# A change to a kernel

A Trainium2 kernel in raw Bass. Each change is traced through the code before it is run; then its result is given, and at the end why.

## The inputs

From the reference program:

~~~python
D_MODEL = 1024
BATCH = 1
SEQ = 512
DEPTH = 1
GRID_W = 64
CTX_LEN = 256
MLA_HEADS = 8
QK_NOPE = 64
QK_ROPE = 32
QK_DIM = QK_NOPE + QK_ROPE
V_DIM = 64
Q_LORA = 384
KV_LORA = 256
ROPE_THETA = 10000.0
Q_BLOCK = 128
F_GROUPS = 4
F_GROUP_DIM = 128
D_F = F_GROUPS * F_GROUP_DIM
OFF_Q = 0
OFF_KV = OFF_Q + Q_LORA
OFF_KPE = OFF_KV + KV_LORA
OFF_F = OFF_KPE + QK_ROPE
OFF_GA = OFF_F + D_F
OFF_GB = OFF_GA + D_MODEL
N_IN = OFF_GB + D_MODEL
N_EXPERTS = 16
D_EXPERT = 512
CAPACITY_FACTOR = 2
EPS = 1e-6
LRU_HEADS = 16
LRU_HEAD_DIM = 64
D_LRU = LRU_HEADS * LRU_HEAD_DIM
SC_GROUPS = 8
SC_GROUP_DIM = 64
D_SC = SC_GROUPS * SC_GROUP_DIM
D_MIX = D_LRU + D_SC
D_IN = 2 * D_LRU + 3 * D_SC
LRU_CONV_WIDTH = 4
SC_CONV_WIDTH = 3
RG_C = 8.0
D_FF = 3 * D_MODEL
FFN_CONV_WIDTH = 3
_drawn_inputs = setup_inputs
def setup_inputs(seed=0):
    out = dict(first_inputs(seed))
    for name, value in second_inputs(seed + 1).items():
        if name != "x":
            out[name + "_2"] = value
    return out
def setup_inputs(seed=0):
    import zlib
    import numpy as np
    out = dict(_drawn_inputs(seed))
    spreads = {}
    factors = {'ctx': 5.746,
     'c_ctx': 4.001,
     'b_mod': 3.425,
     'norm1_g': 8.0,
     'q_a_norm_g': 8.0,
     'kv_a_norm_g': 8.0,
     'w_q_up': 3.367,
     'q_norm_g': 8.0,
     'k_norm_g': 8.0,
     'norm2_g': 7.982,
     'norm1_g_2': 3.651,
     'lru_ba_2': 64.0,
     'lru_bx_2': 64.0,
     'norm2_g_2': 22.408,
     'final_g_2': 7.484,
     'lru_conv_b_2': 8.0}
    for name, (base, spread) in spreads.items():
        noise = np.random.default_rng([zlib.crc32(name.encode()), seed]).standard_normal(out[name].shape)
        drawn = base * np.exp(spread * noise) if base else spread * noise
        out[name] = __import__('jax').numpy.asarray(drawn.astype(out[name].dtype))
    for name, factor in factors.items():
        out[name] = (out[name] * factor).astype(out[name].dtype)
    return out
~~~

## The kernel

This version passes the check below. Parts that the changes do not touch are left out, as marked.

~~~python
import concourse.bass as bass
from concourse import mybir
from contextlib import ExitStack
F32 = mybir.dt.float32
F32R = mybir.dt.float32r
I32 = mybir.dt.int32
U32 = mybir.dt.uint32
ALU = mybir.AluOpType
ACT = mybir.ActivationFunctionType
AX = mybir.AxisListType
P = 128
T = 512
TC = 256
TK = T + TC
D = 1024
KD = D // P
EPS = 1e-6
# ... lines 18 to 25 left out
TT = T // P
KT = TK // P
# ... lines 28 to 49 left out
HH = H // 2
QW = HH * QK
# ... lines 52 to 82 left out
        self.bank, self.freed, self.prev = [], [], []
# ... lines 84 to 206 left out
SUM_BANKS = (7, 6)
# ... lines 208 to 210 left out
def make_plan():
# ... lines 212 to 214 left out
    p.add("ssq_x", by=("rcol_done", 1), bank=5)
# ... lines 216 to 221 left out
    p.add("ssq_cc", by=("rcol_done", 2), bank=7)
# ... lines 223 to 231 left out
    for g in range(NF):
        p.add("f", g, by=("lo_done", SPLITS["f", g] + 1), split=blocks(s1, S1_F + g * 8 * B, 8 if g < NF - 1 else 12))
        if g == 1:
            p.add("kr", by=("kr_done", 1), bank=6)
            p.add("ssq_c", by=("rcol_done", 3), bank=7)
# ... lines 237 to 255 left out
    def four_o(j, bank=None):
# ... lines 257 to 394 left out
def build(nc, stream, cols_d, x_d, ctx_d, router_d, wab_d, rope_t_d, dftc_d, ident_d, iota_d, xt_d, out):
    with ExitStack() as ctx:
# ... lines 397 to 418 left out
        eps, csil = part(24, 1), part(32, 16)
# ... lines 420 to 422 left out
        ny, rcol, kpe_s = part(136, 10), part(146, 10), part(156, KT)
        shift_r = part(168, NE)
        r2 = part(212, 10)
        root = part(208, TT)
# ... lines 427 to 500 left out
        xg = at("xg", R + 32, [P, 2, D])
        ids = at("ids", R + 126.5 + 192 / 256, [P, PAIRS], U32)
        h2t = at("h2t", R + 56, [P, TT, D])
# ... lines 504 to 506 left out
        ye_hi = at("ye_hi", R + 72, [P, D], F32R)
        ye_lo = at("ye_lo", R + 76, [P, D], F32R)
# ... lines 509 to 549 left out
        y_out = at("y_out", R + 16, [P, TT, D])
# ... lines 551 to 556 left out
        psum = nc.alloc_psum_tensor("psum", [P, 8, T], F32)
        first_pre = psum[:, PLAN.bank[TILE["rows", 0]], :]
# ... lines 559 to 592 left out
        cols_done = sem("cols_done")
# ... lines 594 to 610 left out
        rcol_done = sem("rcol_done")
# ... lines 612 to 643 left out
        root_done = sem("root_done")
# ... lines 645 to 653 left out
        freeing = {"act": freed_act, "dve": freed_dve, "lo_done": lo_done, "resid_done": resid_done,
# ... lines 655 to 657 left out
                   "rcol_done": rcol_done, "lru_b_done": lru_b_done, "gcol_done": gcol_done}
# ... lines 659 to 661 left out
        def bank(*name):
            return psum[:, PLAN.bank[TILE[name]], :]
# ... lines 664 to 800 left out
        def _(pe):
            mm = nc.tensor.matmul
            seen = [0]
            def open_tile(*name):
# ... lines 805 to 808 left out
                return psum[:, PLAN.bank[t], :]
# ... lines 810 to 827 left out
            def done(ins):
                ins.then_inc(tile_full, 1)
# ... lines 830 to 856 left out
            def idle_products(n, bank):
                for _ in range(n):
                    mm(psum[:, bank, 0:P], ones[:], ones[:], start=True, stop=True)
            def columns(o, at, src, tiles, rows=P, start=True, stop=True):
                for t in range(tiles):
                    last = mm(o[:, at + t:at + t + 1], src[:, t * P:(t + 1) * P], one[0:rows, :],
                              start=start and t == 0, stop=stop, skip_group_check=True)
                return last
            def broadcast(o, at, tiles, rows=P):
                for t in range(tiles):
                    last = mm(o[0:rows, t * P:(t + 1) * P], rcol[:, at + t:at + t + 1].to_broadcast([P, rows]), ident[:],
# ... lines 868 to 870 left out
            def wait_rcol():
                rcols[0] += 1
                pe.wait_ge(rcol_done, rcols[0])
            def row_sums(o, src, j):
                return mm(o[32 * (j % 4):32 * (j % 4) + 32, :], ones[:, 0:32], src[:, j, :], start=j < 4, stop=j >= 4)
            def sum_columns(name, rows_name, src, tiles):
                o = open_tile(name)
                pe.wait_ge(freed_act, PLAN.freed_count(TILE[rows_name]))
                for t in range(tiles):
                    last = mm(o[:, t:t + 1], src[:, t * P:(t + 1) * P], col("sel"), start=True, stop=True)
# ... lines 881 to 961 left out
            def latent_columns(k):
                o = psum[:, PLAN.bank[TILE["ssq_c"]], :]
                if k == 0:
                    pe.wait_ge(latent_sums, 4)
                for t in range(2 * k, min(2 * k + 2, TT + KT)):
                    src, at_ = (sq_q, t) if t < TT else (sq_kv, t - TT)
                    last = mm(o[:, t:t + 1], src[:, 0, at_ * P:(at_ + 1) * P], one, start=t == 0, stop=True,
# ... lines 969 to 1080 left out
            def pv_pair(h, k):
# ... lines 1082 to 1084 left out
                for s in range(2):
                    last = mm(psum[s * VD:s * VD + VD, 6 + h % 2, :], v[:, k + s, h * VD:h * VD + VD], probs[k + s][:],
# ... lines 1087 to 1120 left out
                if h + 1 < H - 1:
                    max_row(h + 1)
                if h + 2 < H:
                    head_t(h + 2)
            prob_sums(H // 2 - 1)
            att_x = lambda k: (att_hi[:, k, :], att_lo[:, k, :])
            project_two([open_tile("attn_o", j) for j in range(4)],
                        lambda i, k: weights(SPLIT0["wo"], (i * 4 + k) * B, B), att_x, SPLITS["attn", 0], 4)
            for j in range(4, KD):
                done(project(open_tile("attn_o", j), SPLIT0["wo"], j * 4 * B, B, range(4), att_x))
            added = [0]
            def acc_columns(acc):
                added[0] += KD - 2
                pe.wait_ge(sq_added, added[0])
                columns(psum[:, 7, :], 0, acc[:], TT, stop=False)
            def last_columns(norm, buf, slots):
                pe.wait_ge(sq_done, SQ0 + (norm + 1) * KD)
                columns(psum[:, 7, :], 0, buf[:, (KD - 2) % slots, :], TT, start=False).then_inc(cols_done, 1)
            def group_squares(b):
                for i in range(4):
                    pe.wait_ge(sq_done, SQ0 + KD + 4 * b + i + 1)
                    last = mm(psum[32 * i:32 * i + 32, 6, :], ones[:, 0:32], sq_8[:, 4 * b + i, :], start=b == 0, stop=b == 1)
                last.then_inc(group_summed, 1)
            def group_columns():
                pe.wait_ge(rows_copied, 2)
                for t in range(TT):
                    last = mm(psum[:, 7, t:t + 1], sum_rows[:, t * P:(t + 1) * P], col("sel"), start=True, stop=True)
                last.then_inc(cols_done, 1)
            def rstd_rows():
                wait_rcol()
                broadcast(psum[:, 6, :], 0, TT).then_inc(bc_full, 1)
            merged_x = lambda k: (m_hi[:, k, :], m_lo[:, k, :])
            project_two((open_tile("merged", 0), open_tile("merged", 1)),
                        lambda i, k: weights(SPLIT0["w_out"], (i * 8 + k) * B, B), merged_x, SPLITS["m", 0])
            lgr = open_tile("lg_rows")
            pe.wait_ge(router_g_done, 1)
            def logit_rows(b):
                pe.wait_ge(resid_done, KD + 4 * b + 4)
                for i in range(4):
                    last = mm(lgr[32 * i:32 * i + 32, :], router_g[:, 4 * b + i, :], x1[:, 4 * b + i, :],
                              start=b == 0, stop=b == 1)
                return last
            def x_tok(t, half):
                o = open_tile("x_tok", t, half)
                for k in range(4):
                    last = nc.tensor.transpose(o[:, k * P:(k + 1) * P], x1[:, half * 4 + k, t * P:(t + 1) * P], ident[:])
                done(last)
            for j in range(2, KD):
                done(project(open_tile("merged", j), SPLIT0["w_out"], j * 8 * B, B, ks, merged_x))
                if j == 5:
# ... lines 1171 to 1179 stand in the diff
                last = mm(o[:, t * NE:(t + 1) * NE], lg_sb[:, t * P:(t + 1) * P], col("sel", 0, NE), start=True, stop=True)
            done(last)
            for t, half in X_TOK[2:4]:
                x_tok(t, half)
            o = open_tile("aff_t")
            pe.wait_ge(aff_done, 1)
            for t in range(TT):
                last = nc.tensor.transpose(o[0:NE, t * P:(t + 1) * P], aff[:, t, :], ident[:])
            done(last)
            for t, half in X_TOK[4:]:
                x_tok(t, half)
            o = open_tile("work_t")
            idle_products(38, 6)
            pe.wait_ge(work_done, 1)
            for t in range(TT):
                last = nc.tensor.transpose(o[:, t * NE:(t + 1) * NE], work[:, t * P:(t + 1) * P], ident[0:NE, 0:NE])
            done(last)
            pe.wait_ge(freed_act, PLAN.freed_count(TILE["x_tok", TT - 1, 1]))
            idle_products(1, 0)
            o = open_tile("ranks")
            pe.wait_ge(tri_done, 1)
            pe.wait_ge(freed_dve, PLAN.freed_count(TILE["work_t"]))
            mm(o[:, 0:TT * NE], tri[:], chosen_t[:].rearrange("p t e -> p (t e)"), start=True, stop=False)
            for t in range(1, TT):
                last = mm(o[:, t * NE:TT * NE].rearrange("p (t e) -> p t e", e=NE), ones_r[:],
                          chosen_t[:, t - 1:t, :].to_broadcast([P, TT - t, NE]), start=False, stop=t == TT - 1)
            done(last)
            def token_ids(i):
                o = open_tile("ids", i)
                n = 2 if i < OWN_GATES else 6
                if n == 6:
                    pe.wait_ge(affs_done, 1)
                for t in range(TT):
                    pe.wait_ge(picks_done, TT * i + t + 1)
                    last = mm(o[:, 0:n], pick_tok[:, i % 4, t, :], tok_affs[:, t, i, 0:n], start=t == 0, stop=t == TT - 1)
                done(last)
            def dispatch(i, u):
                o = open_tile("xe", i, u)
                pe.wait_ge(gathered[i % 2], 16 * (i // 2 + 1))
                for k in range(4):
                    last = nc.tensor.transpose(o[:, k * P:(k + 1) * P], xg[:, i % 2, (4 * u + k) * P:(4 * u + k + 1) * P],
                                               ident[:])
                done(last)
            def gate_values(i):
                o = open_tile("gates", i)
                pe.wait_ge(affs_done, 1)
                for t in range(TT):
                    last = mm(o[:, 0:4], pick_tok[:, i % 4, t, :], tok_affs[:, t, i, 2:6], start=t == 0, stop=t == TT - 1)
                done(last)
            def onehot(i):
# ... lines 1230 to 1375 left out
            def quarter(q, behind=lambda t: None, last_half=None):
# ... lines 1377 to 1385 left out
                project_two((psum[:, 0, :], psum[:, 1, :]), lambda i, k: ww((i * KD + k) * B), bx, SPLITS["g2", 0])
                behind(1)
                for t in range(2, FFN_TILES):
                    if t == 2 * FQ:
                        bank_free(q, t)
                        bank_free(q, t + 1)
                        for k in range(FQ):
                            pe.wait_ge(lo_done, q * FQ + SPLITS["ff", 0, k] + 1)
                            for i in range(2):
                                last = mm3(psum[:, (t + i) % 5, :], ww((2 * FQ * KD + i * FQ + k) * B),
# ... lines 1396 to 1401 left out
                    if t == FFN_TILES - 1 and last_half is not None:
                        for s in range(2):
                            if s == 0:
                                bank_free(q, t)
                            for k in range(FQ):
                                tok = slice(s * FH, s * FH + FH)
                                last = mm3(psum[:, LAST_BANKS[s], 0:FH], ww((2 * FQ * KD + (KD - 1) * FQ + k) * B),
# ... lines 1409 to 1414 left out
                    o = psum[:, t % 5, :]
# ... lines 1416 to 1434 left out
            def token_tile(n):
                t, half = Y_TILES[n]
                o = psum[:, Y_BANKS[n], :]
# ... lines 1438 to 1453 left out
            def half_columns(s):
                tok = slice(s * FH, s * FH + FH)
                o = psum[:, SUM_BANKS[s], :]
                columns(o, 0, sq_acc3[:, tok], 2, stop=False)
                pe.wait_ge(sq_done, SQ0 + 4 * KD + s)
                columns(o, 0, sq_last[:, (KD - 2) % 4, tok], 2, start=False).then_inc(cols_done, 1)
# ... lines 1460 to 1475 left out
        def _(act):
# ... lines 1477 to 1493 left out
            def hi(dst, src, **kw):
                A(dst, src, ACT.Identity if "bias" in kw else ACT.Copy, **kw).then_inc(hi_done, 1)
            pres = [0]
            def hi_of_pre(dst, src, **kw):
                pres[0] += 1
                act.wait_ge(pre_done, pres[0])
                hi(dst, src, **kw)
# ... lines 1501 to 1512 left out
            def h_hi_part(j):
                hi_of_pre(h_hi[:, j, :], first_pre if j == 0 else pre[:, j % 2, :], bias=mod[:, j, 0:1])
# ... lines 1515 to 1535 left out
            for j in range(KD):
                hi_of_pre(hc_hi[:, j, :], pre[:, j % 2, 0:TC], bias=mod[:, j, 1:2])
# ... lines 1538 to 1540 left out
            def square(dst, src):
                A(dst, src, ACT.Square).then_inc(sq_done, 1)
            for j in range(QL):
                o = take("cq", j)
                square(sq_q[:, j, :], o)
                hi(cq_hi[:, j, :], o, scale=col("q_a_norm_g", j))
            for j in range(KL):
# ... lines 1548 to 1551 left out
                hi(ckv_hi[:, j, 0:T], o, scale=col("kv_a_norm_g", j))
# ... lines 1553 to 1555 left out
            for j in range(KL):
                hi(ckv_hi[:, j, T:TK], o[:, j * TC:(j + 1) * TC], scale=col("kv_a_norm_g", j))
# ... lines 1558 to 1594 left out
            for t in range(KT):
                A(v[:, t, :], take("v", t), ACT.Copy, scale=rcol[:, TT + t:TT + t + 1]).then_inc(freed_act, 1)
            def gain(name):
                return cols[0:QK, COLS[name]:COLS[name] + 1]
            def head_hi(h, part):
                if part == 0:
                    hi(q_hi[h % 2][0:QK, :], take("qT", h)[0:QK, :], scale=gain("q_gain"))
                elif part == 1:
                    hi(k_hi[h % 2][0:QK, 0:T], take("kT", h, 0)[0:QK, :], scale=gain("k_gain"))
                else:
                    hi(k_hi[h % 2][0:QK, T:TK], take("kT", h, 1)[0:QK, 0:TC], scale=gain("k_gain"))
            def max_row(h):
                A(q_hi[h % 2][QK:QK + 1, :], take("mx_row", h)[0:1, :], ACT.Copy, scale=-1.0).then_inc(freed_act, 1)
            def output(h):
                act.wait_ge(o_full, h + 1)
                r0 = (h % 2) * VD
                A(att[r0:r0 + VD, h // 2, :], psum[VD - r0:2 * VD - r0, 6 + h % 2, :], ACT.Copy).then_inc(o_raw, 1)
# ... lines 1612 to 1621 left out
            nc.scalar.preload_act_table(ACT.Exp)
            max_row(0)
            for h in range(H):
                if h + 1 < H:
                    head_hi(h + 1, 0)
                    head_hi(h + 1, 1)
                if h == 0:
                    head_hi(1, 2)
                for k in range(KT):
                    o = take("sT", h, k)
                    if h >= 1:
                        act.wait_ge(psum_done, (KT - 1) * (h - 1) + max(k, 1))
                    A(probs[k][:], o, ACT.Exp, scale=QK ** -0.5).then_inc(freed_act, 1)
                    if k == 0 and 1 <= h < H - 1:
                        head_hi(h + 1, 2)
                    if k == 1 and h >= 1:
                        output(h - 1)
                    if k == 2 and h >= 2 and h % 2 == 0:
                        output_sums(h // 2 - 1)
                    if h == H - 1 and k >= 3:
                        act.wait_ge(att_done, k - 2)
                        hi(att_hi[:, k - 3, :], att[:, k - 3, :])
                if h + 1 < H:
                    max_row(h + 1)
            output(H - 1)
            output_sums(H // 2 - 1)
            act.wait_ge(att_done, 4)
            act.dma_start(x1[:], x_d).then_inc(x_again, 16)
            hi(att_hi[:, 3, :], att[:, 3, :])
            for j in range(KD):
                split_weights(TILE["attn_o", j])
                if j >= 1:
                    hi_of_pre(m_hi[:, j - 1, :], m_tmp[:, (j - 1) % 2, :])
            hi_of_pre(m_hi[:, KD - 1, :], m_tmp[:, (KD - 1) % 2, :])
            added = [0]
            def residual_squares(names, buf, base, slots=2, part=None, acc=None):
                for j in range(KD):
                    if names is not None:
                        split_weights(TILE[names + (j,)])
                    act.wait_ge(resid_done, base + j + 1)
                    if part is not None:
                        hi(b_hi[:, j, :], x1[:, j, :], scale=col(part, j))
                    if acc is None:
                        dst = buf[:, j, :]
                    elif j == 0:
                        dst = acc[:]
                    else:
                        if j > slots:
                            act.wait_ge(sq_added, added[0] + j - slots)
                        dst = buf[:, (j - 1) % slots, :]
                    A(dst, x1[:, j, :], ACT.Square).then_inc(sq_done, 1)
                if acc is not None:
# ... lines 1674 to 1681 stand in the diff
            A(sp_z, sp_z, ACT.Exp, scale=-1.0).then_inc(act_seq, 1)
            for t, half in X_TOK:
                o = take("x_tok", t, half)
                w = slice(half * T, half * T + T)
                A(h2t[:, t, w], o, ACT.Copy, scale=rcol[:, t:t + 1]).then_inc(freed_act, 1)
            def dispatched(i, u):
                o = take("xe", i, u)
                for j in range(4):
                    k = 4 * u + j
                    ins = A(xe[:, i % 2, k, :], o[:, j * P:(j + 1) * P], ACT.Identity, bias=mod[:, 3 * KD + k, 0:1],
                            scale=a2[:, k:k + 1])
                ins.then_inc(freed_act, 1)
            nc.scalar.preload_act_table(ACT.Silu)
            for u in range(2):
                dispatched(0, u)
            for i in range(PAIRS):
                full(act, "gate_e", i)
                if i == 0:
                    act.wait_ge(slots_done, 1)
                if i >= 1:
                    act.wait_ge(act_done, i)
                A(gate_s[:], bank("gate_e", i), ACT.Silu).then_inc(silu_e, 1)
                if i + 1 < PAIRS:
                    dispatched(i + 1, 0)
                    dispatched(i + 1, 1)
                act.wait_ge(gcol_done, GATE_COLUMNS.index(i) + 1)
                for half in range(2):
                    split_weights(TILE["ye", i, half])
                    full(act, "ye", i, half)
                    hi(ye_hi[:, half * T:half * T + T], bank("ye", i, half), scale=gcol[:, i:i + 1])
            act.dma_start(wab[:], wab_d).then_inc(wab_in, 16)
            def next_part(j):
                act.wait_ge(resid_done, RES2 - KD + j + 1)
                hi(b_hi[:, j, :], x1[:, j, :], scale=col("norm1_g_2", j))
            def next_square(j):
                A(sq_8[:, j, :], x1[:, j, :], ACT.Square).then_inc(sq_done, 1)
            next_part(0)
            split_weights(TILE["combine", PAIRS - 1, 1])
            for j in range(1, 4):
                next_part(j)
            for j in range(4, KD):
                next_square(j - 4)
                next_part(j)
            for j in range(4, KD):
                next_square(j)
            split_weights(TILE["combine", PAIRS - 1, KD - 1] + 1)
            act.wait_ge(group_summed, 2)
            A(sum_rows[:], psum[:, 6, :], ACT.Copy).then_inc(rows_copied, 1)
            def lru_gates(j):
                A(lru_a[:, j, :], take("lru_r", j), ACT.Sigmoid, bias=col("lru_ba_2", j)).then_inc(freed_act, 1)
                o = take("lru_i", j)
                for s in range(2):
                    a, b = slice(s * HD, s * HD + HD), slice((1 - s) * HD, (1 - s) * HD + HD)
                    ins = A(lru_b[a, j, :], o[b, :], ACT.Sigmoid, bias=cols[a, COLS["lru_bx_2"] + j:COLS["lru_bx_2"] + j + 1])
                ins.then_inc(lru_i_done, 1)
                act.wait_ge(freed_act, PLAN.freed_count(TILE["lru_r", j]))
                A(lru_v[:, j, :], lru_a[:, j, :], ACT.Tanh, scale=c8[:, j:j + 1]).then_inc(av_done, 1)
            def lru_decay():
                for j in range(LRU):
                    A(lru_a[:, j, :], lru_a[:, j, :], ACT.Exp, scale=nc8[:, j:j + 1]).then_inc(act_seq, 1)
# ... lines 1742 to 1746 left out
                for j in range(LRU):
                    A(lru_v[:, j, :], lru_v[:, j, :], ACT.Sqrt).then_inc(mult_done, 1)
# ... lines 1749 to 1775 left out
            nc.scalar.preload_act_table(ACT.Gelu_apprx_tanh)
# ... lines 1777 to 1779 left out
            for q in range(QUARTERS):
                for i in range(FQ):
                    g = q * FQ + i
                    for half, name, acc in ((0, "ff_g", acc_g), (1, "ff_u", acc_u)):
# ... lines 1784 to 1789 left out
                        A(acc[:, g % 2, :], o, ACT.Copy, scale=wcol).then_inc(acc_done, 1)
# ... lines 1791 to 1798 left out
            nc.scalar.preload_act_table(ACT.Sqrt)
            for j in range(KD - 1):
# ... lines 1801 to 1804 left out
                A(x_gain[:, j, :], x1[:, j, :], ACT.Copy, scale=col("final_g_2", j)).then_inc(x_gain_done, 1)
# ... lines 1806 to 1811 left out
            def square_root(s):
                act.wait_ge(cols_done, 4 + s)
                A(root[:, 2 * s:2 * s + 2], psum[:, SUM_BANKS[s], 0:2], ACT.Sqrt, scale=1.0 / D, bias=eps)\
                    .then_inc(root_done, 1)
            def first_half(t):
                act.wait_ge(rcol_done, 7 + t // 2)
                act.wait_ge(y_full, (1, 2, 5, 6)[t])
                A(y_out[:, t, 0:T], psum[:, Y_BANKS[2 * t], :], ACT.Copy, scale=rcol[:, t:t + 1]).then_inc(y_act, 1)
# ... lines 1820 to 1828 left out
        def _(dve):
            V = nc.vector
            n = [0]
            def link(ins):
                n[0] += 1
                ins.then_inc(dve_seq, 1)
                dve.wait_ge(dve_seq, n[0])
            def pre_(ins):
                ins.then_inc(pre_done, 1)
            def lo(dst, src, hi_part, *name):
                dve.wait_ge(hi_done, SPLITS[name] + 1)
                return V.tensor_tensor(dst, src, hi_part.bitcast(F32), ALU.subtract)
# ... lines 1841 to 1845 left out
            V.memset(eps, EPS).then_inc(z_done, 1)
# ... lines 1847 to 1857 left out
            def modulation_b(c):
# ... lines 1859 to 1865 left out
                acc = psum[:, 7, c % 2 * 2 * B:(c % 2 + 1) * 2 * B].rearrange("p (m c) -> p m c", m=2)
# ... lines 1867 to 1873 left out
            def inverse_norms(src, n, groups):
                v_, t, y = src[:, 32:32 + n], src[:, 48:48 + n], ny[:, 0:n]
                for a, m, scale in groups:
                    link(V.tensor_scalar(v_[:, a:a + m], src[:, a:a + m], scale, EPS, ALU.mult, ALU.add))
                newton(v_, t, y, rcol[:, 0:n]).then_inc(rcol_done, 1)
            def newton(v_, t, y, r):
                link(V.tensor_scalar(t.bitcast(I32), v_.bitcast(I32), 1, None, ALU.logical_shift_right))
                link(V.tensor_scalar(y.bitcast(I32), t.bitcast(I32), -1.0, float(0x5F3759DF), ALU.mult, ALU.add))
                for i in range(3):
                    link(V.scalar_tensor_tensor(out=t, in0=v_, scalar=-0.5, in1=y, op0=ALU.mult, op1=ALU.mult))
# ... lines 1884 to 1893 left out
            def mk0(src, a, r, w):
                def f(j):
# ... lines 1896 to 1899 left out
                    dst = first_pre if w == "h" and j == 0 else pre[:, j % 2, 0:src.shape[2]]
                    return V.scalar_tensor_tensor(out=dst, in0=src[:, j, :], scalar=a[:, j:j + 1],
                                                  in1=r, op0=ALU.mult, op1=ALU.mult)
                return f
            def lo0(dst, hi_t, i, w, width):
                def f(j):
                    dve.wait_ge(hi_done, SPLITS[w, j] + 1)
                    src = first_pre if w == "h" and j == 0 else pre[:, j % 2, 0:width]
                    return V.scalar_tensor_tensor(out=dst[:, j, :], in0=src, scalar=mod[:, j, i:i + 1],
# ... lines 1909 to 1913 left out
            inverse_norms(take("ssq_x"), 4, [(0, 4, 1.0 / D)])
# ... lines 1915 to 1920 left out
            inverse_norms(take("ssq_cc"), 2, [(0, 2, 1.0 / D)])
# ... lines 1922 to 1924 left out
            def latent_lo(dst, src, hi_part, gain, *name):
                dve.wait_ge(hi_done, SPLITS[name] + 1)
                V.scalar_tensor_tensor(out=dst, in0=src, scalar=gain, in1=hi_part.bitcast(F32), op0=ALU.mult,
                                       op1=ALU.subtract).then_inc(lo_done, 1)
            sums = [0]
            def latent_sum(dst, src, squares):
                dve.wait_ge(sq_done, 5 + squares)
                V.tensor_tensor(dst, dst, src, ALU.add).then_inc(latent_sums, 1)
# ... lines 1933 to 1954 left out
            def rotary_keys():
# ... lines 1956 to 1965 left out
                src, sin = view(k_raw[:, 0:TT, :]), view(rope_k[:, TT:2 * TT, :])
                for t in range(TT):
                    ins = V.tensor_tensor(k_sw[:, t, :, :, :], src[:, t, :, ::-1, :], sin[:, t, :, :, :], ALU.mult)
# ... lines 1969 to 1977 left out
            dve.wait_ge(rcol_done, 3)
            V.tensor_tensor(r2, rcol, rcol, ALU.mult)
# ... lines 1980 to 1996 left out
            def q_sums(half):
                v_ = bank("uq", half, 0)[:, QW:QW + TT * HH]
                for t in range(TT):
# ... lines 2000 to 2003 left out
                    ins = V.tensor_reduce(v_[:, t * HH:(t + 1) * HH], sqs_q[:, n % 2, :].rearrange("p (h d) -> p h d", h=HH),
# ... lines 2005 to 2008 left out
                link(V.tensor_tensor(v_.rearrange("p (t h) -> p t h", h=HH), v_.rearrange("p (t h) -> p t h", h=HH),
                                     rows_of(r2), ALU.mult))
                link(V.tensor_scalar(v_, v_, 1.0 / QK, EPS, ALU.mult, ALU.add))
                link(newton(v_, bank("uq", half, 0)[:, QW + 32:QW + 32 + TT * HH], qk_y[:, 0:TT * HH],
                            r_q[:, half, :, :].rearrange("p t h -> p (t h)")))
                link(V.tensor_tensor(r_q[:, half, :, :], r_q[:, half, :, :], rows_of(rcol), ALU.mult))
# ... lines 2015 to 2065 left out
            link(V.tensor_scalar(ks_v[:], ks_v[:], 1.0 / QK, EPS, ALU.mult, ALU.add))
# ... lines 2067 to 2069 left out
            link(V.tensor_tensor(r_nope, r_k[:], rcol[:, TT:TT + KT].unsqueeze(2).to_broadcast([P, KT, H]), ALU.mult))
# ... lines 2071 to 2096 left out
            def head_output(h):
                dve.wait_ge(o_raw, h + 1)
                r0 = (h % 2) * VD
                V.tensor_tensor(att[r0:r0 + VD, h // 2, :], psum[r0:r0 + VD, 6 + h % 2, :], att[r0:r0 + VD, h // 2, :],
                                ALU.add).then_inc(o_sum, 1)
            def pair_output(j, s):
# ... lines 2103 to 2106 left out
                link(V.reciprocal(r[:], r[:]))
# ... lines 2108 to 2112 left out
            head_lo(0)
            four_gate(5)
            maxima(0, gate_behind)
            four_gate(7)
            free(V.tensor_copy(shift_r, take("shift_r")[:, 0:NE]))
            for h in range(H):
                if h + 1 < H:
                    head_lo(h + 1)
                    maxima(h + 1)
                if h >= 1:
                    head_output(h - 1)
                if h >= 2:
                    pair_output(h // 2 - 1, h % 2)
            for j in range(3):
                lo(att_lo[:, j, :], att[:, j, :], att_hi[:, j, :], "attn", j).then_inc(lo_done, 1)
            head_output(H - 1)
            for s in range(2):
                pair_output(H // 2 - 1, s)
            lo(att_lo[:, 3, :], att[:, 3, :], att_hi[:, 3, :], "attn", 3).then_inc(lo_done, 1)
            link(V.scalar_tensor_tensor(out=a2, in0=mod[:, 4 * KD:5 * KD, 0], scalar=1.0, in1=col("norm2_g", 0, KD),
                                        op0=ALU.add, op1=ALU.mult))
            link(V.memset(router_g[:], 0.0))
            V.tensor_tensor(router_g[:, :, 0:NE], router[:], a2.unsqueeze(2).to_broadcast([P, KD, NE]), ALU.mult).then_inc(router_g_done, 1)
            for j in range(KD + 1):
                if j < KD:
                    o = take("attn_o", j)
                    if j >= 2:
                        dve.wait_ge(lo_done, SPLITS["m", j - 2] + 1)
                    free(V.tensor_tensor(m_tmp[:, j % 2, :], o, ga[:, j, :], ALU.mult))
                    dve.wait_ge(freed_dve, PLAN.freed_count(TILE["attn_o", j]))
                    pre_(V.tensor_tensor(m_tmp[:, j % 2, :], m_tmp[:, j % 2, :], gbf[:, j, :], ALU.add))
                if j >= 1:
                    lo(m_lo[:, j - 1, :], m_tmp[:, (j - 1) % 2, :], m_hi[:, j - 1, :], "m", j - 1).then_inc(lo_done, 1)
            def residual(j, name, base, scale=None):
                o = take(*name)
                if scale is None:
                    ins = V.tensor_tensor(x1[:, j, :], o, x1[:, j, :], ALU.add)
                else:
                    ins = V.scalar_tensor_tensor(out=x1[:, j, :], in0=o, scalar=scale, in1=x1[:, j, :],
                                                 op0=ALU.mult, op1=ALU.add)
                ins.then_inc(resid_done, 1)
            nrms, added = [0], [0]
            def add_square(norm, j, acc, buf, slots):
                if not 1 <= j < KD - 1:
                    return
                dve.wait_ge(sq_done, SQ0 + norm * KD + j + 1)
                V.tensor_tensor(acc[:], acc[:], buf[:, (j - 1) % slots, :], ALU.add).then_inc(sq_added, 1)
                added[0] += 1
                dve.wait_ge(sq_added, added[0])
            def inverse():
# ... lines 2163 to 2168 stand in the diff
            def rstd_kept():
                link(V.tensor_copy(rstd_s[:], rstd_rows()))
                return rstd_s[:]
            def low_part(part, k, gain):
                dve.wait_ge(hi_done, SPLITS[part, k] + 1)
                V.scalar_tensor_tensor(out=b_lo[:, k, :], in0=x1[:, k, :], scalar=col(gain, k),
                                       in1=b_hi[:, k, :].bitcast(F32), op0=ALU.mult, op1=ALU.subtract)\
                    .then_inc(lo_done, 1)
            def next_residual(j):
                residual(j, ("combine", PAIRS - 1, j), RES2 - KD, mod[:, 5 * KD + j, 0:1])
            def next_low(k):
                low_part("g", k, "norm1_g_2")
            def residual_parts(name, base, gain, part, scale_of, summed=lambda k: None):
                for j in range(KD + 1):
                    if j < KD:
                        residual(j, name + (j,), base, scale_of(j))
                    if j >= 1:
                        low_part(part, j - 1, gain)
                        summed(j - 1)
            lam = col("lru_lambda_2", 0, LRU)
            link(V.tensor_scalar(sp_s, lam, -1.0, None, ALU.mult))
            V.tensor_tensor(sp_z, lam, sp_s, ALU.max).then_inc(sp_done, 1)
            dve.wait_ge(x_again, 16)
            V.memset(ones_row[:], 1.0)
            V.tensor_copy(ones_r[:], ones[:])
            V.tensor_copy(tok_affs[:, :, :, 0:2], col("tok", 0, 2 * TT).rearrange("p (t c) -> p t c", c=2).unsqueeze(2)
                          .to_broadcast([P, TT, PAIRS, 2]))
            V.memset(slots_r[:].bitcast(F32), 0.0)
            V.memset(pair_r[:].bitcast(F32), 0.0)
            V.tensor_tensor_scan(tri[:], ones[:], ident[:], 0.0, ALU.mult, ALU.add).then_inc(tri_done, 1)
# ... lines 2199 to 2205 stand in the diff
            link(V.tensor_tensor(aff[:], aff[:], shift_r.unsqueeze(1).to_broadcast([P, TT, NE]), ALU.add))
            link(V.tensor_reduce(aff_m[:], aff[:], AX.X, ALU.max))
            V.tensor_tensor(aff[:], aff[:], aff_m[:].unsqueeze(2).to_broadcast([P, TT, NE]), ALU.subtract).then_inc(logit_max, 1)
            dve.wait_ge(aff_exp, 1)
            link(V.tensor_reduce(aff_s[:], aff[:], AX.X, ALU.add))
            link(V.reciprocal(aff_s[:], aff_s[:]))
            V.tensor_tensor(aff[:], aff[:], aff_s[:].unsqueeze(2).to_broadcast([P, TT, NE]), ALU.mult).then_inc(aff_done, 1)
            o = take("aff_t")[0:NE, :]
            for r in range(CAP // 8):
                src = o if r == 0 else work[:]
                link(V.max(top8[:], src))
                ins = V.match_replace(out=work[:], in_to_replace=top8[:], in_values=src, imm_value=-1.0)
                if r == 0:
                    free(ins)
                    dve.wait_ge(freed_dve, PLAN.freed_count(TILE["aff_t"]))
                elif r < CAP // 8 - 1:
                    link(ins)
                else:
                    ins.then_inc(work_done, 1)
            free(V.tensor_scalar(chosen_t[:].rearrange("p t e -> p (t e)"), take("work_t")[:, 0:TT * NE], 0.0, None, ALU.is_lt))
            dve.wait_ge(freed_dve, PLAN.freed_count(TILE["work_t"]))
            free(V.tensor_tensor(slots_tok[:].rearrange("p t e -> p (t e)"), take("ranks")[:, 0:TT * NE],
                                 chosen_t[:].bitcast(F32).rearrange("p t e -> p (t e)"), ALU.mult))
            dve.wait_ge(freed_dve, PLAN.freed_count(TILE["ranks"]))
            def picks(i):
                if i >= 4:
                    full(dve, "gates" if i - 4 < OWN_GATES else "ids", i - 4)
                for t in range(TT):
                    V.tensor_tensor(pick_tok[:, i % 4, t, :].rearrange("p (e c) -> p e c", e=2),
                                    slots_tok[:, t, 2 * i:2 * i + 2].unsqueeze(2).to_broadcast([P, 2, CAP]),
                                    iota[:].unsqueeze(1).to_broadcast([P, 2, CAP]), ALU.is_equal).then_inc(picks_done, 1)
            def combined(i, j):
                residual(j, ("combine", i, j), 0, mod[:, 5 * KD + j, 0:1])
            def token_ids(i):
                o = take("ids", i)
                if i >= OWN_GATES:
                    gate_columns(i, o[:, 2:6])
                V.tensor_copy(ids[:, i:i + 1], o[:, 0:1]).then_inc(ids_done, 1)
            def gate_columns(i, o):
                V.tensor_reduce(gcol[0:CAP, i:i + 1], o[0:CAP, 0:2], AX.X, ALU.add)
                V.tensor_reduce(gcol[CAP:P, i:i + 1], o[CAP:P, 2:4], AX.X, ALU.add).then_inc(gcol_done, 1)
            def places(i):
                if i < OWN_GATES:
                    gate_columns(i, take("gates", i))
                free(V.tensor_scalar(place[:, i % 2, :], take("onehot", i), col("slot"), None, ALU.is_equal))
            picks(0)
            token_ids(0)
            picks(1)
            token_ids(1)
            dve.wait_ge(work_done, 1)
# ... lines 2256 to 2277 left out
            link(V.reciprocal(sp_s2, sp_s2))
# ... lines 2279 to 2325 left out
            inverse()
# ... lines 2327 to 2382 left out
                link(V.tensor_tensor_scan(lru_v[:, j, :], lru_a[:, j, :], lru_b[:, j, :], 0.0, ALU.mult, ALU.add))
            for j in range(LRU + 1):
                if j < LRU:
                    o = take("lru_gate", j)
                    V.tensor_tensor(o, o, rstd, ALU.mult).then_inc(gl_in, 1)
                if j >= 1:
                    k = j - 1
                    o = bank("lru_gate", k)
                    dve.wait_ge(gl_done, k + 1)
                    pre_(V.tensor_tensor(o, o, lru_v[:, k, :], ALU.mult))
                    lo(ylru_lo[:, k, :], o, ylru_hi[:, k, :], "y_lru", k).then_inc(lo_done, 1)
            residual_parts(("mix_o",), RES2, "norm2_g_2", "g2", lambda j: None,
                           lambda k: add_square(2, k, sq_acc2, sq_2, 4))
            inverse()
            rstd = rstd_kept()
            cw = COLS["ffn_conv_w_2"]
            for q in range(QUARTERS):
                for i in range(FQ + 1):
                    if i < FQ:
                        g = q * FQ + i
                        for half, name, acc in ((0, "ff_g", acc_g), (1, "ff_u", acc_u)):
                            tap = lambda k: cols[:, cw + half * 3 * FF + k * FF + g:cw + half * 3 * FF + k * FF + g + 1]
                            o = take(name, q, i)
                            V.tensor_tensor(o, o, rstd, ALU.mult).then_inc(ffz_done, 1)
                            dve.wait_ge(acc_done, 2 * g + half + 1)
                            a = acc[:, g % 2, :]
                            link(V.scalar_tensor_tensor(out=a[:, 1:T], in0=o[:, 0:T - 1], scalar=tap(1), in1=a[:, 1:T],
                                                        op0=ALU.mult, op1=ALU.add))
                            done_sem = (accg_done, accu_done)[half]
                            V.scalar_tensor_tensor(out=a[:, 2:T], in0=o[:, 0:T - 2], scalar=tap(0), in1=a[:, 2:T],
                                                   op0=ALU.mult, op1=ALU.add).then_inc(done_sem, 1)
                        dve.wait_ge(accu_done, g + 1)
                        dve.wait_ge(glu_done, g + 1)
                        if g >= 2:
                            p = SPLITS["ff", (g - 2) // FQ, (g - 2) % FQ]
                            dve.wait_ge(lo_done, p + 1)
                        pre_(V.tensor_tensor(ff_pre[:, g % 2, :], acc_u[:, g % 2, :], ff_gl[:, g % 2, :], ALU.mult))
                    if i >= 1:
                        g = q * FQ + i - 1
                        lo(ff_lo[:, i - 1, :], ff_pre[:, g % 2, :], ff_hi[:, i - 1, :], "ff", q, i - 1).then_inc(lo_done, 1)
                if q == 0:
                    V.tensor_scalar(diag_g[:], ident[:], col("final_g_2", KD - 1), None, ALU.mult).then_inc(diag_done, 1)
                for j in range(KD if q < QUARTERS - 1 else KD - 1):
                    residual(j, ("ff_o", q, j), RES2 + (1 + q) * KD)
                    if q == QUARTERS - 1:
                        add_square(3, j, sq_acc3, sq_last, 4)
            def half_residual(s):
                dve.wait_ge(tile_full, TILE["ff_o", QUARTERS - 1, KD - 1] + 1 + s)
                tok = slice(s * FH, s * FH + FH)
                V.tensor_tensor(x1[:, KD - 1, tok], psum[:, LAST_BANKS[s], 0:FH], x1[:, KD - 1, tok], ALU.add)\
                    .then_inc(resid_done, 1)
# ... lines 2434 to 2448 stand in the diff
                V.tensor_scalar(y_out[:, t, T:D], psum[:, Y_BANKS[2 * t + 1], :], rcol[:, t:t + 1], None, ALU.mult)\
                    .then_inc(y_dve, 1)
            half_residual(0)
            half_inverse(0)
            half_residual(1)
            second_half(0)
            second_half(1)
            half_inverse(1)
            second_half(2)
            second_half(3)
def kernel(**inputs):
    import numpy as np
    import concourse.bacc as bacc
    from concourse.bass_utils import run_bass_kernel_spmd as run
    a = {k: np.ascontiguousarray(v) for k, v in inputs.items()}
    f = np.float32
    def tiles(w, m=B):
        k, n = w.shape
        return w.reshape(k // P, P, n // m, m).transpose(1, 2, 0, 3).reshape(P, -1)
    def rows(w):
        return w.reshape(-1, P, w.shape[1]).transpose(1, 0, 2).reshape(P, -1)
    def pad(parts, total):
        out = np.zeros((P, total), f)
        for off, p in parts:
            out[:, off:off + p.shape[1]] = p
        return out
    tt = np.arange(T)
    ang = 2 * np.pi * ((tt[:, None] * tt[None, :]) % T) / T
    norm = 1.0 / np.sqrt(T * P)
    dft = rows(np.concatenate([np.cos(ang[:, :FH + 1]), -np.sin(ang[:, 1:FH])], axis=1).astype(f))
    cc = np.arange(P)
    angc = 2 * np.pi * ((cc[:, None] * cc[None, :]) % P) / P
    dftc = np.concatenate([np.cos(angc) * norm, np.sin(angc) * norm], axis=1).astype(f)
    nfreq = ROPE // 4
    inv = (1.0 / (f(10000.0) ** (np.arange(nfreq, dtype=f) / f(nfreq)))).astype(f)
    rope = np.zeros((ROPE, 2, T), f)
    for axis, pos in enumerate((tt // 64, tt % 64)):
        an = (pos.astype(f)[:, None] * inv[None, :]).astype(f)
        an = np.concatenate([an, an], axis=1).T
        rope[axis * 16:axis * 16 + 16, 0] = np.cos(an)
        rope[axis * 16:axis * 16 + 16, 1] = np.sin(an)
    swap = (np.arange(ROPE) // 16) * 16 + (np.arange(ROPE) + 8) % 16
    sign = np.where(np.arange(ROPE) % 16 < 8, -1.0, 1.0).astype(f)
    rope_t = np.zeros((P, 2 * TT + 4, ROPE), f)
    rope_t[:, :TT] = rope[:, 0].T.reshape(TT, P, ROPE).transpose(1, 0, 2)
    rope_t[:, TT:2 * TT] = (rope[:, 1].T * sign).reshape(TT, P, ROPE).transpose(1, 0, 2)
    for i, name in enumerate(("q_norm_g", "k_norm_g")):
        rope_t[:, 2 * TT + 2 * i] = a[name][0][NOPE:]
        rope_t[:, 2 * TT + 2 * i + 1] = a[name][0][NOPE:][swap]
    iota = np.broadcast_to(np.arange(1, CAP + 1, dtype=f), (P, CAP))
    w_mod = a["w_mod"][0]
    mod_a = [w_mod[k * P:(k + 1) * P, base + q * 2 * P:base + (q + 1) * 2 * P]
             for q in range(4) for base in (0, D) for k in range(KD)]
# ... lines 2502 to 2578 left out
    out = nc.dram_tensor("out", (P, TT, D), F32, kind="ExternalOutput").ap()
    xt = nc.dram_tensor("xt", (T, D), F32, kind="Internal").ap()
# ... lines 2581 to 2583 left out
    return y.transpose(1, 0, 2).reshape(1, T, D)
~~~

## The check

Each version is built for the chip and then run in the instruction-level simulator with its race detector on. The run must end, and the outputs must be finite and agree with the reference within bounds. A version can fail by a data race, a semaphore race, a deadlock, NaN or inf, wrong values, a read of memory that it has not written, or a refusal by the build. The simulator fills memory that was never written with NaN and refuses most reads of bytes that still belong to an earlier tile.

## Change 1, to the kernel above

~~~diff
--- before.py
+++ after.py
@@ -1171,9 +1171,9 @@
                     logit_rows(0)
             acc_columns(sq_acc)
             x_tok(0, 0)
+            done(logit_rows(1))
             last_columns(0, sq, 2)
             rcols[0] += 1
-            done(logit_rows(1))
             x_tok(0, 1)
             o = open_tile("logits")
             for t in range(TT):
@@ -1674,8 +1674,12 @@
                     added[0] += KD - 2
                 if names is not None:
                     split_weights(TILE[names + (KD - 1,)] + 1)
+            nc.scalar.preload_act_table(ACT.Sqrt)
             residual_squares(("merged",), sq, KD, acc=sq_acc)
             A(lg_sb[:], take("lg_rows"), ACT.Copy).then_inc(rows_copied, 1)
+            act.wait_ge(cols_done, 1)
+            A(root[:], psum[:, 7, 0:TT], ACT.Sqrt, scale=1.0 / D, bias=eps).then_inc(root_done, 1)
+            nc.scalar.preload_act_table(ACT.Exp)
             act.wait_ge(logit_max, 1)
             A(aff[:], aff[:], ACT.Exp).then_inc(aff_exp, 1)
             act.wait_ge(sp_done, 1)
@@ -2163,6 +2167,15 @@
                 nrms[0] += 1
                 dve.wait_ge(cols_done, nrms[0])
                 inverse_norms(psum[:, 7, :], TT, [(0, TT, 1.0 / D)])
+            def root_inverse(src, n_, at_, roots):
+                v_, t_, y = src[:, 32:32 + n_], src[:, 48:48 + n_], ny[:, at_:at_ + n_]
+                dve.wait_ge(root_done, roots)
+                V.tensor_scalar(v_, src[:, 0:n_], 1.0 / D, EPS, ALU.mult, ALU.add)
+                link(V.reciprocal(y, root[:, at_:at_ + n_]))
+                link(V.scalar_tensor_tensor(out=t_, in0=v_, scalar=-0.5, in1=y, op0=ALU.mult, op1=ALU.mult))
+                link(V.tensor_tensor(t_, t_, y, ALU.mult))
+                V.scalar_tensor_tensor(out=rcol[:, at_:at_ + n_], in0=t_, scalar=1.5, in1=y, op0=ALU.add, op1=ALU.mult)\
+                    .then_inc(rcol_done, 1)
             def rstd_rows():
                 dve.wait_ge(bc_full, nrms[0] - 1)
                 return psum[:, 6, :]
@@ -2199,7 +2212,9 @@
             for j in range(KD):
                 residual(j, ("merged", j), KD, mod[:, 2 * KD + j, 0:1])
                 add_square(0, j, sq_acc, sq, 2)
-            inverse()
+            nrms[0] += 1
+            dve.wait_ge(cols_done, nrms[0])
+            root_inverse(psum[:, 7, :], TT, 0, 1)
             dve.wait_ge(rcol_done, 4)
             lg = take("logits")[:, 0:TT * NE].rearrange("p (t e) -> p t e", t=TT)
             link(V.tensor_tensor(aff[:], lg, rcol[:, 0:TT].unsqueeze(2).to_broadcast([P, TT, NE]), ALU.mult))
@@ -2434,15 +2449,7 @@
             def half_inverse(s):
                 nrms[0] += 1
                 dve.wait_ge(cols_done, nrms[0])
-                src = psum[:, SUM_BANKS[s], :]
-                v_, t_, y = src[:, 32:34], src[:, 48:50], ny[:, 2 * s:2 * s + 2]
-                dve.wait_ge(root_done, s + 1)
-                V.tensor_scalar(v_, src[:, 0:2], 1.0 / D, EPS, ALU.mult, ALU.add)
-                link(V.reciprocal(y, root[:, 2 * s:2 * s + 2]))
-                link(V.scalar_tensor_tensor(out=t_, in0=v_, scalar=-0.5, in1=y, op0=ALU.mult, op1=ALU.mult))
-                link(V.tensor_tensor(t_, t_, y, ALU.mult))
-                V.scalar_tensor_tensor(out=rcol[:, 2 * s:2 * s + 2], in0=t_, scalar=1.5, in1=y, op0=ALU.add, op1=ALU.mult)\
-                    .then_inc(rcol_done, 1)
+                root_inverse(psum[:, SUM_BANKS[s], :], 2, 2 * s, s + 2)
             def second_half(t):
                 dve.wait_ge(rcol_done, 7 + t // 2)
                 dve.wait_ge(y_full, (3, 4, 7, 8)[t])
~~~

### Trace

1. The hunks, in order.
- Hunk 1 (PE): `done(logit_rows(1))` moves ahead of `last_columns(0, sq, 2)`. Touches the `lg_rows` bank, bank 7, `tile_full`, `cols_done`, `resid_done`, `sq_done`.
- Hunk 2 (ACT): adds a Sqrt preload, `act.wait_ge(cols_done, 1)`, a Sqrt from `psum[:, 7, 0:TT]` into `root[:]` with `root_done` +1, and an Exp preload.
- Hunk 3 (DVE): new helper `root_inverse`, the old `half_inverse` body with width `n_`, offset `at_`, wait value `roots`.
- Hunk 4 (DVE): the first `inverse()` becomes `nrms[0] += 1`, the `cols_done` wait and `root_inverse(psum[:, 7, :], TT, 0, 1)`.
- Hunk 5 (DVE): `half_inverse` calls the helper with `roots = s + 2`.

2. `tile_full` order. `last_columns` increments `cols_done`, not `tile_full`. The `done` sequence stays `x_tok(0,0)`, `lg_rows`, `x_tok(0,1)`, `logits`, so the plan's counts still match.

3. Does the PE swap close a cycle? `logit_rows(1)` waits `resid_done >= KD + 4 + 4 = 16`. The ACT squares wait `base + j + 1` with base 8: 9 at j=0, 13 at j=4, 16 at j=7, so 16 is the last merged residual. `last_columns` waits `sq_done >= SQ0 + 8`, the j=7 square, which itself waits for 16. The moved wait is thus the weaker one. ACT then runs `take("lg_rows")`, its copy, and waits `cols_done >= 1`. PE reaches `last_columns` right after `logit_rows(1)`, needing only squares ACT has already issued. DVE waits `cols_done >= 1`, then `root_done >= 1`; ACT's `logit_max` wait comes after the Sqrt. No engine waits on something behind its own stall.

4. PE group flags. Bank 7 holds an open group: `acc_columns` starts it (`start and t == 0`, `stop=False`), `last_columns` adds with `start=False`. `logit_rows(1)` now runs between them, b=1, so `start=False`; it clears no written-bits anywhere. Its own group, opened by `logit_rows(0)`, now has fewer matmuls in between than before, and `last_columns` has no start either. Both sums are unchanged.

5. `root_done` counts. Increments, all on ACT: the new Sqrt gives 1, `square_root(0)` gives 2, `square_root(1)` gives 3. Printed waits: 1 in hunk 4, 2 and 3 in `half_inverse(0)` and `(1)`. The Trainium skill, "PSUM — Partial Sum Buffer", gives the ScalarE queue as strict FIFO, and the first increment is separated from the others by long chains of waits. Each value names one increment. Lines 1820 to 1828, which call `square_root`, are left out. The printed code shows no other wait on `root_done`.

6. `nrms`, `cols_done`, `rcol_done`. The replaced `inverse()` did `nrms[0] += 1` and one `rcol_done` increment; the replacement does both. `nrms` runs 1 here, 2 and 3 at the later `inverse()` calls, 4 and 5 in the halves, matching `act.wait_ge(cols_done, 4 + s)`. `rcol_done` is 3 after `ssq_x`, `ssq_cc`, `ssq_c`, becomes 4 here, and `dve.wait_ge(rcol_done, 4)` follows. The final `7 + t // 2` still lines up.

7. Bank 7 among three engines. The same PSUM page states that any two engines on one bank and quadrant collide, reads included. Before the change only DVE touched bank 7 after `cols_done`. Now: PE writes columns 0:4 and increments `cols_done` on its last matmul, and matmuls complete in program order. ACT reads 0:4 after that wait. DVE passes the same wait, so could it overlap ACT? `dve.wait_ge(root_done, roots)` stands before the first access, `V.tensor_scalar(v_, src[:, 0:n_], ...)`, and the increment is attached to the Sqrt itself. Overlap is excluded by that line.

8. The next PE write into bank 7. Whatever kept it behind DVE's last bank access in the old code is needed again. The old last access was inside `newton`, ending in the `rcol_done` increment; the new last access is the read of `t_` in the instruction that increments `rcol_done`. ACT's read precedes it through `root_done`. The plan's bank list for `x_tok`, `logits` and `aff_t` is left out. The swap puts `x_tok(0, 1)` directly after `last_columns`; it came after `last_columns` before too, while DVE worked in bank 7, so the exposure window of bank 7 (from `cols_done` 1 to `rcol_done` 4) covers the same PE tiles.

9. The unlinked `tensor_scalar`. It writes `v_` (columns 32:36) with no increment; the reader is two instructions later. Is the read stale? Between them stands `link(V.reciprocal(...))`, whose wait on `dve_seq` holds the reader until the reciprocal completes. The Trainium skill, "VectorE: DVE Perf Modes", lists both a semaphore and one intervening DVE instruction as removing the same-engine stale read. `t_` (48:52) is written, linked, rewritten, linked, read. `y = ny[:, 0:4]` is written by the linked reciprocal; its earlier use ended before `rcol_done` reached 3.

10. Operands. `root = part(208, TT)` covers 208:212 and `r2` begins at 212, so `root[:]` is [128, 4] like the source. Each DVE instruction has one PSUM tensor input at most: `v_` with SBUF `y`, `t_` with `y`. PSUM writes are fp32. `eps` is set by `V.memset(eps, EPS).then_inc(z_done, 1)` at the kernel's start; ACT has by then waited on `resid_done`, incremented by much later DVE instructions. `root` is written whole before the reciprocal reads it.

11. Overwrites. `root[:, 0:2]` is rewritten by `square_root(0)` after `cols_done >= 4`, which descends through DVE residuals issued after the linked reciprocal. `rcol[:, 0:4]` is written at the same point of the DVE stream as before, now after one more wait. Earlier tenants of 208:212 would come from lines 420 to 427, partly left out; the printed parts (`shift_r` 168:184, `kpe_s` 156:162) do not overlap.

12. Tables and values. Between the Sqrt preload and the Sqrt run Square, Copy and `split_weights`; Exp is preloaded before the Exp of `aff`. The arithmetic: v = s/1024 + eps, y = 1/sqrt(v), t = -0.5·v·y², result (t + 1.5)·y, one Newton step. A table error e becomes about 1.5·e²; the Trainium skill, "ScalarE: Activation LUTs", measures 58 ULP against a loose budget of 65536 ULP, which would give about 1e-4 at worst. Sums of squares keep v positive, so the root is finite.

13. Weighing. No fault follows from the printed lines. The riskiest new access is ACT's read of bank 7 beside DVE's work there, closed by `dve.wait_ge(root_done, roots)` with value 1, and on the PE side by `act.wait_ge(cols_done, 1)`. What remains rests on the unprinted bank plan. The forecast is a pass.

Verdict before the run: it passes the check (chance of passing: 85 in 100).

### Result

The version passed the check.

## Why change 1 passed

A near version failed with a data race:

~~~text
PsumBankConflict: PSUM bank conflict (core 0): Activation READ(psum) and the earlier DVE WRITE(psum) both use PSUM bank 7, partitions 0-31, and nothing orders them: the earlier instruction is DVE instruction #585 and engine Activation is only synchronized with DVE instructions through #584.
Prior Instruction I-10012 : DVE TensorScalarPtr wait:S[cols_done]>=1 out=[dt.float32@psum_set+3616:[[4096, 128], [1, 4]]] in=[dt.float32@psum_set+3584:[[4096, 128], [1, 4]], 0.0009765625, 0.000001] op0=AluOpType.mult reverse0=False op1=AluOpType.add reverse1=False apply_transpose=False is_tensor_scalar_addr=False is_scalar_tensor_tensor=False is_tensor_tensor_scan=False negate_second_output=False 
[cut]
~~~

From that version to this one:

~~~diff
--- before.py
+++ after.py
@@ -2170,6 +2170,6 @@
             def root_inverse(src, n_, at_, roots):
                 v_, t_, y = src[:, 32:32 + n_], src[:, 48:48 + n_], ny[:, at_:at_ + n_]
+                dve.wait_ge(root_done, roots)
                 V.tensor_scalar(v_, src[:, 0:n_], 1.0 / D, EPS, ALU.mult, ALU.add)
-                dve.wait_ge(root_done, roots)
                 link(V.reciprocal(y, root[:, at_:at_ + n_]))
                 link(V.scalar_tensor_tensor(out=t_, in0=v_, scalar=-0.5, in1=y, op0=ALU.mult, op1=ALU.mult))
~~~

The fragile place is PSUM bank 7 once `cols_done` reaches 1. That one increment now releases two engines: ACT for the new Sqrt from `psum[:, 7, 0:TT]`, and DVE for `root_inverse(psum[:, 7, :], TT, 0, 1)`. The deciding rule comes from the Trainium skill, "PSUM — Partial Sum Buffer": two engines on one bank and quadrant collide even at disjoint columns. The message applies the same rule.

The line that keeps it right is `dve.wait_ge(root_done, roots)`, placed ahead of DVE's first bank access. The increment sits on the Sqrt itself, so DVE starts only after ACT's read has completed.

The near version put `V.tensor_scalar(v_, src[:, 0:n_], ...)` above that wait. I-10012 is this instruction in the first call: it carries `wait:S[cols_done]>=1`, reads at 3584 = 7 × 512 (bank 7, column 0), writes 4 columns at 3616 = 3584 + 32 (`v_`), and multiplies by 0.0009765625 = 1/1024. The Activation read is likely the new Sqrt, which waits only on `cols_done`; the cut message does not print it. It reads columns 0:4 while the write goes to 32:36, so no byte is shared and the conflict is by bank. Neither version was run on a chip.

The trace in hindsight. Step 7 decided it: it asked whether DVE could overlap ACT in bank 7 and closed on the place of `dve.wait_ge(root_done, roots)`, the line the near version moved. Step 13 named the same access.

Step 8 is false in "covers the same PE tiles": before the change `logit_rows(1)` ran after `last_columns`, inside that window, and now runs before it, so the window holds one tile fewer, which is harmless.

Step 5 (other `root_done` waits), step 8 (bank plan, end of `newton`) and step 11 (earlier tenants of 208:212) rested on left-out lines; the pass settles them for the simulator only. Step 12's error bound is a calculation, not run.

To carry over. When a change gives a second engine a read of a PSUM bank released by a semaphore that another engine already waits on, check that the wait ordering the two stands before the first access to that bank, not only before the first use of the new result.
